# A change to a kernel

A Trainium2 kernel in raw Bass. Each change is traced through the code before it is run; then its result is given, and at the end why.

## The inputs

From the reference program:

~~~python
D_MODEL = 1024
BATCH = 1
SEQ = 256
DEPTH = 1
DEC_BATCH = 8
DEC_SEQ = 8
PAST_LEN = 2048
PAGE_SIZE = 128
N_META = 16
HEAD_DIM = 64
A_WIDTH = D_MODEL // 2
A_HEADS = A_WIDTH // HEAD_DIM
B_WIDTH = D_MODEL // 2
B_HEADS = B_WIDTH // HEAD_DIM
W_LORA = 64
A_LORA = 64
G_LORA = 128
A_PROJ = 3 * A_WIDTH + W_LORA + A_LORA + G_LORA
B_PROJ = 3 * B_WIDTH + B_HEADS
P_TOTAL = A_PROJ + B_PROJ + 2 * D_MODEL
N_GROUPS = 4
EXP_PER_GROUP = 8
N_EXPERTS = N_GROUPS * EXP_PER_GROUP
TOP_K_IN_GROUP = 2
EXPERT_FF = D_MODEL // 4
Q_BLOCK = 128
RMS_EPS = 1e-6
GN_EPS = 64e-5
NEG_INF = -1e30
kernel_name = 'rwkv7_fox_gated_hier_moe_step'
~~~

The reference program's inputs, by name, type and shape:

~~~text
x_prompt: float32 [1, 256, 1024]
x_sample: float32 [8, 8, 1024]
cache_k: float32 [1, 160, 128, 8, 64]
cache_v: float32 [1, 160, 128, 8, 64]
cache_logf: float32 [1, 160, 128, 8]
state_rwkv: float32 [1, 8, 8, 64, 64]
state_shift: float32 [1, 8, 1792]
page_table: int32 [8, 16]
meta_tokens: float32 [16, 1024]
ln1_w: float32 [1, 1024]
w_in: float32 [1, 1024, 5384]
rwkv_mu: float32 [1, 1792]
rwkv_w0: float32 [1, 512]
rwkv_w2: float32 [1, 64, 512]
rwkv_a0: float32 [1, 512]
rwkv_a2: float32 [1, 64, 512]
rwkv_g2: float32 [1, 128, 512]
rwkv_k_k: float32 [1, 512]
rwkv_k_a: float32 [1, 512]
rwkv_r_k: float32 [1, 8, 64]
rwkv_lnx_w: float32 [1, 512]
rwkv_lnx_b: float32 [1, 512]
fox_q_norm: float32 [1, 64]
fox_k_norm: float32 [1, 64]
fox_f_bias: float32 [1, 8]
proj_a: float32 [1, 512, 1024]
proj_b: float32 [1, 512, 1024]
w_out: float32 [1, 1024, 1024]
ln2_w: float32 [1, 1024]
router_grp: float32 [1, 1024, 4]
router_exp: float32 [1, 1024, 32]
exp_w1: float32 [1, 32, 1024, 256]
exp_w3: float32 [1, 32, 1024, 256]
exp_w2: float32 [1, 32, 256, 1024]
ln_f: float32 [1024]
~~~

## The kernel

This version passes the check below. Parts that the changes do not touch are left out, as marked.

~~~python
import math
import concourse.bass as bass
from concourse import mybir
from contextlib import ExitStack
DM, SEQ, NMETA, HD = 1024, 256, 16, 64
DB, DS = 8, 8
PAGE, NPAGES = 128, 16
AW = BW = DM // 2
NH = AW // HD
NPAIR = NH // 2
LORA, GL = 64, 128
AP_ = 3 * AW + 2 * LORA + GL
NG, EPG, FF = 4, 8, 256
NE = NG * EPG
LP = NMETA + SEQ
NS = DB * DS
T = LP + NS
P = 128
KT = DM // P
ROWS = [P, P, T - 2 * P]
NT = len(ROWS)
ATILES = AP_ // P
ZC = 1 + LP + DB * (1 + DS)
TW = NT * P
# ... lines 25 to 28 left out
RMS_EPS, GN_EPS, NEG = 1e-6, 64e-5, -1e30
SLOTS, SLOT = 8, 2048
CAP = 32
QE = P // CAP
NQD = NE // QE
MAXOV = 2 * (T - NMETA) // (CAP + 1)
MU, W0, A0, KK, KA, RK, LNW, LNB = (0, ATILES, ATILES + 4, ATILES + 8, ATILES + 12, ATILES + 16,
# ... lines 36 to 39 left out
        self.eng, self.sem, self.n, self.at = eng, sem, 0, 0
# ... lines 41 to 47 left out
class Space:
    def __init__(self, tensor, lo, hi):
        self.t, self.at, self.hi = tensor, lo, hi
    def __call__(self, *shape, parts=P):
        n = math.prod(shape)
        assert self.at + n <= self.hi, (self.at, n, self.hi)
        v = self.t[0:parts, self.at:self.at + n]
        self.at += n
        if len(shape) > 1:
            names = [f"d{i}" for i in range(len(shape))]
            v = v.rearrange(f"p ({' '.join(names)}) -> p {' '.join(names)}",
                            **{a: s for a, s in zip(names[1:], shape[1:])})
        return v
# ... lines 61 to 63 left out
def build(nc, A, O):
    f32, i32 = mybir.dt.float32, mybir.dt.int32
    ALU, ACT, AX = mybir.AluOpType, mybir.ActivationFunctionType, mybir.AxisListType
    add, sub, mult, vmax, vmin = ALU.add, ALU.subtract, ALU.mult, ALU.max, ALU.min
    ctx = ExitStack()
    sems = {}
    def S(name):
        if name not in sems:
            sems[name] = nc.alloc_semaphore(name=name)
        return sems[name]
# ... lines 74 to 77 left out
    with ctx:
        NF = 53000
        arena = ctx.enter_context(nc.sbuf_tensor("arena", [P, NF], f32))
        pt_row = ctx.enter_context(nc.sbuf_tensor("pt_row", [1, DB * NPAGES], i32))
        pt_col = ctx.enter_context(nc.sbuf_tensor("pt_col", [P, 1], i32))
        bank = [ctx.enter_context(nc.psum_tensor(f"bank{i}", [P, 512], f32)) for i in range(8)]
        slot = [arena[:, i * SLOT:(i + 1) * SLOT] for i in range(SLOTS)]
        full = [S(f"slot_full{i}") for i in range(SLOTS + 7)]
        keep = Space(arena, SLOTS * SLOT, NF)
        ident = keep(P)
        ones = keep(P)
        headones = keep(P)
        tri_tok = keep(P)
        n_st, n_ts, m_si = (keep(NT, CH) for _ in range(3))
# ... lines 92 to 98 stand in the diff
        obT = keep(NPAIR, T)
        q_all = keep(DB, NPAIR, 2 * DS)
        knT = keep(NPAIR, NS)
        newmask = keep(DB, NH, DS, parts=DS)
        base = keep.at
# ... lines 104 to 109 left out
        za = sp1(ATILES, ZC)
# ... lines 111 to 137 left out
        def page_numbers(sp, s, b):
            return [sp.value_load(pt_row[0:1, bass.ds(b * NPAGES + 4 * (s % 4) + n, 1)], min_val=0,
                                  max_val=A["ck"].shape[0] - 1) for n in range(4)]
        def load_pages(sp, s, pages):
            src = A["ck"] if s < 4 else A["cv"]
# ... lines 143 to 158 stand in the diff
                sp.dma_start(xt[0:NMETA, 0, :], A["meta"]).then_inc(S("x_in0"), 16)
                sp.dma_start(xt[NMETA:P, 0, :], A["xp"][0:P - NMETA, :]).then_inc(S("x_in0"), 16)
                sp.dma_start(xt[:, 1, :], A["xp"][P - NMETA:2 * P - NMETA, :]).then_inc(S("x_in1"), 16)
                sp.dma_start(xt[0:NMETA, 2, :], A["xp"][2 * P - NMETA:SEQ, :]).then_inc(S("x_in2"), 16)
                sp.dma_start(xt[NMETA:ROWS[2], 2, :], A["xs"]).then_inc(S("x_in2"), 16)
                sp.dma_start(lnb, ln_row[0, :].partition_broadcast(P)).then_inc(S("ln_in"), 16)
                for c, pair in enumerate(zslots):
                    for half, s in enumerate(pair):
                        sp.dma_start(slot[s], A["w_zb"][c, half]).then_inc(full[s], 16)
                for c, s in enumerate(aslots):
# ... lines 169 to 179 stand in the diff
                def mask(ap, pattern, op, fill, basev, cmul):
                    ch(nc.gpsimd.affine_select(out=ap, in_=ap, compare_op=op, fill=fill, base=basev,
                                               pattern=pattern, channel_multiplier=cmul))
                ch(nc.gpsimd.memset(ident, 0.0))
                mask(ident, [[-1, P]], ALU.not_equal, 1.0, 0, 1)
# ... lines 185 to 216 left out
                ch(nc.gpsimd.memset(tri_tok, 1.0))
                mask(tri_tok, [[1, P]], ALU.is_gt, 0.0, 0, -1)
# ... lines 219 to 224 stand in the diff
                pool.sem_inc(S("masks_ready"), 1)
                pool.wait_ge(S("lf_ready"), 1)
                out = S("out_done")
                for dst, dst_s, src in ((O["lf_p"], O["lf_s"], lf),):
                    nc.gpsimd.dma_start(dst[0:P, :], src[:, 0, :]).then_inc(out, 16)
                    nc.gpsimd.dma_start(dst[P:2 * P, :], src[:, 1, :]).then_inc(out, 16)
                    nc.gpsimd.dma_start(dst[2 * P:LP, :], src[0:NMETA, 2, :]).then_inc(out, 16)
                    nc.gpsimd.dma_start(dst_s, src[NMETA:ROWS[2], 2, :]).then_inc(out, 16)
                pool.wait_ge(S("cn_ready"), 1)
                nc.gpsimd.dma_start(A["cn_dram"], cn_tm[NMETA:ROWS[2], :]).then_inc(S("cn_out"), 16)
                pool.wait_ge(S("cn_out"), 16)
                nc.gpsimd.dma_start(cn8, A["cn_dram"].rearrange("(b t) h -> t b h", t=DS)).then_inc(S("cn_in"), 16)
# ... lines 237 to 386 left out
            def _(dve):
# ... lines 388 to 458 left out
                for e in range(2):
                    src = qkT[e * HD:(e + 1) * HD, 0:4, LP:T].rearrange("p g (b t) -> p b g t", b=DB)
# ... lines 461 to 481 left out
            def _(sp):
                pass
# ... lines 484 to 578 left out
        sp3 = Space(arena, base + ATILES * ZC, NF)
        low = Space(arena, base, base + ATILES * ZC)
        gate = sp3(NPAIR, T)
        bonus = sp3(NPAIR, T)
        ar = sp3(5, NPAIR, TW)
# ... lines 584 to 589 stand in the diff
        lora = sp3(2, AW)
        reset = bonus[:, 0, :]
        f4 = lambda a: a.rearrange("p g t -> p (g t)")
        dv = diff.rearrange("p j t -> p (j t)")
        tmp, pex, pin = (dv[:, i * NPAIR * T:(i + 1) * NPAIR * T].rearrange("p (g t) -> p g t", g=NPAIR)
                         for i in range(3))
        AL, BE, KA_, RH, VV = range(5)
# ... lines 597 to 696 stand in the diff
                    ch(nc.vector.scalar_tensor_tensor(out=pex[:, g, :], in0=ar[:, RH, g, 0:T],
# ... lines 698 to 715 stand in the diff
                dve.wait_ge(S("pex_ready"), 1)
                ch(nc.vector.tensor_tensor(arT(AL), kkr, pex, mult))
# ... lines 718 to 757 left out
        with nc.Block("rwkv_pairs") as block:
            @block.sync
            def _(sp):
                for g in range(NPAIR):
                    for b in range(DB):
                        sp.dma_start(stin[hs[b % 2], g, b // 2, :].rearrange("p (h k) -> p h k", h=2),
                                     A["state"][b, 2 * g:2 * g + 2].rearrange("h v k -> v h k"))\
                            .then_inc(S(f"w_state{g}"), 16)
                for g in range(NPAIR):
                    sp.wait_ge(S("w_so_sb"), g + 1)
                    for b in range(DB):
# ... lines 769 to 774 stand in the diff
                                 soutp[hs[g % 2], g // 2, :].rearrange("p (h k) -> p h k", h=2)).then_inc(S("w_out"), 16)
                sp.wait_ge(S("w_out"), 16 * (NPAIR * DB + NPAIR))
# ... lines 777 to 801 left out
            def _(pe):
# ... lines 803 to 807 left out
                def prepare(g):
# ... lines 809 to 816 left out
                    b0 = 2 + 2 * (g % 2)
# ... lines 818 to 935 left out
                for c in range(NCH):
# ... lines 937 to 946 left out
                    for src, val, first in ((ke_tm, v_tm, True), (be_tm, um, False)):
                        if not first:
                            pe.wait_ge(S("w_um"), c + 1)
                        for g in range(NPAIR):
                            for h in range(2):
                                mm = mm_(bank[0][hs[h], g * P + h * HD:g * P + h * HD + HD], src[r, g, j, hs[h]],
# ... lines 953 to 959 stand in the diff
                            for i in range(4):
# ... lines 961 to 973 left out
            def _(act):
                cp = lambda out, in_, **k: nc.scalar.activation(out, in_, ACT.Copy, **k)
# ... lines 976 to 990 left out
                for n in (2, 3, 4):
                    for g in range(NPAIR):
                        act.wait_ge(S("w_lx"), NPAIR * (n - 1) + g + 1)
                        act.wait_ge(S("w_ly"), NPAIR * (n - 1) + g + 1)
                        cp(nn[:, g].rearrange("p h j c -> p (h j c)"), bank[2 * g][:, 0:192]).then_inc(S("w_lx_sb"), 1)
                for g in range(NPAIR):
                    act.wait_ge(S("w_s0T"), g + 1)
                    cp(s0c[:, g].rearrange("p b v -> p (b v)"), bank[2 * g][:, :]).then_inc(S("w_s0_sb"), 1)
                wv = wt.rearrange("p g j (i c) -> p (g j) i c", i=4)
                act.wait_ge(S("w_wt"), 1)
                for i in (2, 3):
                    cp(wv[:, :, i, :], bank[i][:, 0:384].rearrange("p (a c) -> p a c", c=CH)).then_inc(S("w_wt_sb"), 1)
                for g in range(NPAIR):
                    act.wait_ge(S("w_x"), g + 1)
                    cp(um[:, g], b3(4 + g)).then_inc(S("w_x_sb"), 1)
                for g in range(NPAIR):
                    act.wait_ge(S("w_os"), g + 1)
# ... lines 1008 to 1013 stand in the diff
                act.wait_ge(S("w_sp_ps"), 1)
                cp(soutp.rearrange("p q t -> p (q t)"), bank[4][:, 0:2 * P]).then_inc(S("w_sp_sb"), 1)
# ... lines 1016 to 1097 left out
        oo = low(NPAIR, T)
        osq = low(NPAIR, T)
# ... lines 1100 to 1119 left out
        pTn = sp5(NH * DS, parts=DS)
        vnew = sp5(2, BW, parts=DS)
# ... lines 1122 to 1131 stand in the diff
                ch(nc.gpsimd.affine_select(out=tri_key, in_=tri_key, compare_op=ALU.is_gt, fill=0.0, base=0,
                                           pattern=[[-1, P]], channel_multiplier=1))
                ch(nc.gpsimd.affine_select(out=after, in_=tri_key, compare_op=ALU.is_ge, fill=0.0, base=NPAGES - 1,
# ... lines 1135 to 1143 left out
            @block.tensor
            def _(pe):
# ... lines 1146 to 1162 stand in the diff
                for g in range(NPAIR):
                    dve.wait_ge(S("om_ps"), g + 1)
# ... lines 1165 to 1185 stand in the diff
        cache_fills = [kneed(DB - 1, m) for m in range(4)] + [first_fill[4 + m] + 64 for m in range(4)]
        def page_load(eng, dst, src, page, sem):
# ... lines 1188 to 1193 stand in the diff
                for b in range(1, DB):
                    for m in range(4):
                        pages = [sp.value_load(pt_row[0:1, b * NPAGES + 4 * m + n:b * NPAGES + 4 * m + n + 1])
                                 for n in range(4)]
# ... lines 1198 to 1203 stand in the diff
                for n in range(4, SLOTS):
                    sp.wait_ge(S("pv_ps"), 4 * (DB - 1) + n - 3)
                    sp.dma_start(slot[n], merge_load(n)).then_inc(full[n], 16)
# ... lines 1207 to 1317 left out
            def _(act):
# ... lines 1319 to 1332 left out
                for b in range(DB):
# ... lines 1334 to 1336 left out
                    for i in range(5):
                        src, dst = ((bank[i][:, :].rearrange("p (n k) -> p n k", k=32), pp[:, :, 32 * i:32 * i + 32])
# ... lines 1339 to 1348 left out
            def _(dve):
# ... lines 1350 to 1356 left out
                def turn_bias(b):
                    src = bass.AP(rsuf.tensor, rsuf.offset + b * NPAGES * NH, [rsuf.ap[0], [NH, NPAGES], [1, 32]])
# ... lines 1359 to 1413 left out
        retire()
# ... lines 1415 to 1426 stand in the diff
                sp.dma_start(xt6[0:NMETA, 0, :], A["meta"]).then_inc(S("xr_in"), 16)
                sp.dma_start(xt6[NMETA:P, 0, :], A["xp"][0:P - NMETA, :]).then_inc(S("xr_in"), 16)
# ... lines 1429 to 1473 stand in the diff
                                                  w[:, k % 2, half * 512:(half + 1) * 512],
                                                  start=(k == 0), stop=(k == KT - 1))
                            if k == KT - 1:
# ... lines 1477 to 1490 stand in the diff
                    pool.wait_ge(S("tg_sb"), 2 * d + 2)
                    nc.gpsimd.tensor_tensor(mT[:, d, :], tga[:, d % 2, :], tgb[:, d % 2, :], add)\
                        .then_inc(S("m_ready"), 1)
# ... lines 1494 to 1506 stand in the diff
                    for half in range(2):
                        c = slice(half * 512, (half + 1) * 512)
                        dve.wait_ge(S("ho_ps"), 2 * i + half + 1)
                        nc.vector.tensor_tensor(h2[0:r, i, c], bank[2 * i + half][0:r, :], xt6[0:r, i, c], add)
# ... lines 1511 to 1536 left out
            def _(sp):
                sp.dma_start(lnb2, ln_row[1, :].partition_broadcast(P)).then_inc(S("ln2_in"), 16)
                sp.dma_start(wr, A["w_r"]).then_inc(S("wr_in"), 16)
                for part in (1, 2):
                    for j in range(QE):
                        expert_load(sp, 0, part, j)
            @block.gpsimd
            def _(pool):
                ch = Chain(pool, S("route_pool"))
                for i in range(8):
                    ch(nc.gpsimd.memset(desc[:, i:i + 1], float(EPG - i)))
                ch(nc.gpsimd.iota(iot, pattern=[[1, P]], base=0, channel_multiplier=0,
                                  allow_small_or_imprecise_dtypes=True))
                ch(nc.gpsimd.memset(one32, 1.0))
                ch(nc.gpsimd.memset(tokmask, 1.0))
                for pat, b, m in (([[P, NT]], -NMETA, 1), ([[-P, NT]], T - 1, -1)):
                    ch(nc.gpsimd.affine_select(out=tokmask, in_=tokmask, compare_op=ALU.is_ge, fill=0.0, base=b,
                                               pattern=pat, channel_multiplier=m))
                pool.sem_inc(S("rconst"), 1)
# ... lines 1556 to 1700 left out
        hT = sp9(2, P)
        yg = sp9(DM)
        osel, oselw = (sp9(NT, P) for _ in range(2))
        ofull = full[12:15]
        ow = wslot[12:15]
        efills = [mfills[s] + 32 if s < SLOTS else 0 for s in range(3 * QE)]
        OVQ = 3
        used = ("w13a_used", "w13b_used")
        ybank = (0, 1, 2, 3, 6, 7)
        with nc.Block("moe") as block:
            @block.sync
            def _(sp):
                for q in range(1, NQD):
                    for part in range(3):
                        sp.wait_ge(S(used[part] if part < 2 else "y_ps"), q if part < 2 else 2 * q)
                        for j in range(QE):
                            expert_load(sp, q, part, j)
                    if q == OVQ - 1:
                        n_pass = sp.value_load(np_i[0:1, 0:1], min_val=1, max_val=MAXOV)
                        with sp.Fori(0, n_pass) as p:
                            e = sp.value_load(gop_i[0:1, bass.ds(p, 1)], min_val=0, max_val=NE - 1)
                            sp.wait_ge(S("o_free"), p + 1)
                            for part in range(3):
                                sp.dma_start(ow[part], A["w_exp"][bass.ds(e, 1), part]
                                             .rearrange("a p n -> (a p) n")).then_inc(ofull[part], 16)
            @block.tensor
            def _(pe):
# ... lines 1728 to 1741 left out
                def hidden(q):
# ... lines 1743 to 1745 left out
                    for k in range(KT):
                        part = k // 4
# ... lines 1748 to 1966 left out
            def _(sp):
                sp.dma_start(lnb2, ln_row[2, :].partition_broadcast(P)).then_inc(S("lnf_in"), 16)
                sp.wait_ge(S("y_ready"), 1)
                sp.dma_start(O["y_p"][0:P - NMETA, :], x2[NMETA:P, 0, :]).then_inc(S("y_out"), 16)
                sp.wait_ge(S("y_ready"), 2)
                sp.dma_start(O["y_p"][P - NMETA:2 * P - NMETA, :], x2[:, 1, :]).then_inc(S("y_out"), 16)
                sp.wait_ge(S("y_ready"), 3)
                sp.dma_start(O["y_p"][2 * P - NMETA:SEQ, :], x2[0:NMETA, 2, :]).then_inc(S("y_out"), 16)
                sp.dma_start(O["y_s"], x2[NMETA:ROWS[2], 2, :]).then_inc(S("y_out"), 16)
                sp.wait_ge(S("y_out"), 64)
            @block.scalar
            def _(act):
                for i, n in enumerate(ROWS):
                    nc.scalar.activation(jk[0:n, i, :], h2[0:n, i, :], ACT.Square,
                                         accum_out=ss[0:n, i:i + 1]).then_inc(S("ss3"), 1)
                act.wait_ge(S("ms3"), 1)
                nc.scalar.activation(rt, ms, ACT.Sqrt).then_inc(S("rt3"), 1)
            @block.vector
            def _(dve):
                ch = Chain(dve, S("final_dve"))
                dve.wait_ge(S("ss3"), 3)
                nc.vector.tensor_scalar(ms, ss, 1.0 / DM, RMS_EPS, mult, add).then_inc(S("ms3"), 1)
                dve.wait_ge(S("rt3"), 1)
                ch(nc.vector.reciprocal(rstd, rt))
                dve.wait_ge(S("lnf_in"), 16)
                for i, n in enumerate(ROWS):
                    nc.vector.scalar_tensor_tensor(out=x2[0:n, i, :], in0=h2[0:n, i, :], scalar=rstd[0:n, i:i + 1],
                                                   in1=lnb2[0:n, :], op0=mult, op1=mult).then_inc(S("y_ready"), 1)
def kernel(**inputs):
# ... lines 1996 to 2004 left out
    w_gate = w_in[:, g0:].reshape(KT, P, 2, DM // P, P).transpose(3, 1, 0, 2, 4)
    pa = x["proj_a"][0].reshape(4, P, DM // (2 * P), 2, P)
    pb = x["proj_b"][0].reshape(4, P, DM // (2 * P), 2, P)
    w_proj = _np.stack([pa, pb]).transpose(3, 2, 4, 0, 1, 5)
# ... lines 2009 to 2037 left out
    A, O, maps = {}, {}, {}
# ... lines 2039 to 2041 left out
        A[n] = nc.dram_tensor("in_" + n, a.shape, _mybir.dt.from_np(a.dtype), kind="ExternalInput").ap()
    for n, s in outs.items():
        O[n] = nc.dram_tensor("out_" + n, s, _mybir.dt.float32, kind="ExternalOutput").ap()
    A["cn_dram"] = nc.dram_tensor("cn_dram", (NS, NH), _mybir.dt.float32, kind="Internal").ap()
# ... lines 2046 to 2054 left out
~~~

## The check

Each version is built for the chip and then run in the instruction-level simulator with its race detector on. The run must end, and the outputs must be finite and agree with the reference within bounds. A version can fail by a data race, a semaphore race, a deadlock, NaN or inf, wrong values, a read of memory that it has not written, or a refusal by the build. The simulator fills memory that was never written with NaN and refuses most reads of bytes that still belong to an earlier tile. The race detector takes semaphore waits and drains, with what follows from them, as order. Queue order serves between TensorE's matmuls and transposes, except in the row-tile case below; on another engine it does not order a compute instruction's write after an earlier compute instruction's read, whatever the distance. It also counts as data races, when nothing orders them, two engines on one PSUM bank and 32-partition quadrant, reads included; two matmuls from different row tiles of one tiling mode into one bank and quadrant; and two Pool instructions in which different Q7 cores both read or both write the same 16 partitions, the cores being counted from each operand's start partition. A wait on an engine's compute instruction covers its earlier compute instructions. Most reads of SBUF or PSUM bytes last written under another tensor's name are refused, padding included.

## Change 1, to the kernel above

~~~diff
--- before.py
+++ after.py
@@ -92,7 +92,7 @@
         cm4 = keep(4)
         ident32 = keep(CH)
         prm = keep(NPRM)
-        lfb = keep(P)
+        half_bc = keep(P)
         small = keep(256)
         mark_x = keep.at
         xnT = keep(KT, T)
@@ -143,16 +143,26 @@
             for n in range(4):
                 sp.dma_start(slot[s][:, n * BW:(n + 1) * BW],
                              src[bass.ds(pages[n], 1)].rearrange("a p n -> (a p) n")).then_inc(full[s], 16)
+        gates_dram = nc.dram_tensor("gates_dram", (2 * (DM // P), P, T), f32, kind="Internal").ap()
+        NGT = 2 * (DM // P)
+        GT_PRE, GT_PAIRS = 10, 12
+        stage = [arena[:, NF - (2 - i) * T:NF - (1 - i) * T] for i in range(2)]
         def merge_load(n):
-            if n >= 12:
-                return A["w_out"][n - 12]
-            dd, part = divmod(n, 3)
-            return A["w_proj"][dd] if part == 2 else A["w_gate"][2 * dd + part]
+            return A["w_proj"][n] if n < 4 else A["w_out"][n - 4]
+        def gate_mm(pe, j, b, ks):
+            n, a = divmod(j, 2)
+            if a == 0 and ks[0] == 0:
+                pe.wait_ge(full[n], first_fill[n])
+            w = slot[n].rearrange("p (k a n) -> p k a n", k=KT, a=2)
+            for k in ks:
+                mm = nc.tensor.matmul(bank[b][:, 0:T], w[:, k, a, :], xnT[:, k, :], start=(k == 0), stop=(k == KT - 1))
+            return mm
         def expert_load(sp, q, part, j):
             s = QE * part + j
             sp.dma_start(wslot[s], A["w_exp"][QE * q + j, part]).then_inc(full[s], 16)
         zslots = [(0, 1), (2, 3), (4, 5)]
         aslots = [6, 7, 0, 1, 2, 3, 4]
+        first_fill = [16 * (2 + (s in aslots)) if s < 6 else 32 for s in range(SLOTS)]
         with nc.Block("proj") as block:
             @block.sync
             def _(sp):
@@ -169,11 +179,13 @@
                     if s < 6:
                         sp.wait_ge(S("zb_ps"), 3 * (s // 2) + 3)
                     sp.dma_start(slot[s], A["w_za"][c]).then_inc(full[s], 16)
+                for s in (5, 6, 7, 0, 1, 2, 3, 4):
+                    if s == 5:
+                        sp.wait_ge(S("zb_ps"), 9)
+                    else:
+                        sp.wait_ge(S("za_ps"), 2 * aslots.index(s) + 2)
+                    sp.dma_start(slot[s], A["w_gate"][s]).then_inc(full[s], 16)
                 sp.wait_ge(S("pt_in"), 32)
-                for s in (5, 6, 7, 0, 1, 2, 3, 4):
-                    if s != 5:
-                        sp.wait_ge(S("za_ps"), 2 * aslots.index(s) + 2)
-                    load_pages(sp, s, page_numbers(sp, s, 0))
             @block.gpsimd
             def _(pool):
                 ch = Chain(pool, S("pool_self"))
@@ -219,6 +231,9 @@
                 ch(nc.gpsimd.memset(headones, 0.0))
                 ch(nc.gpsimd.memset(headones[0:HD, 0:HD], 1.0))
                 ch(nc.gpsimd.memset(headones[HD:P, HD:P], 1.0))
+                ch(nc.gpsimd.memset(half_bc, 0.0))
+                for i in range(4):
+                    mask(half_bc.rearrange("p (e d) -> p e d", e=2), [[-16, 2], [0, HD]], ALU.not_equal, 1.0, -32 * i, 1)
                 ch(nc.gpsimd.memset(newmask, 0.0))
                 mask(newmask, [[0, DB], [0, NH], [1, DS]], ALU.is_ge, NEG, 0, -1)
                 ch(nc.gpsimd.memset(q_all, 0.0))
@@ -584,6 +599,7 @@
         pend = sp3(NPAIR, NCH + DB)
         mark3 = sp3.at
         diff = sp3(ATILES, ZC - 1)
+        DIFF = {12: 0, 13: 1, 4: 2, 5: 3, 6: 4, 7: 5, 0: 6, 1: 7, 2: 8, 3: 9, 8: 10, 9: 11, 10: 12, 11: 13}
         kraw, sg, av, cs = (sp3(NPAIR, T) for _ in range(4))
         kkr = sp3(NPAIR, T)
         z12, z13, thw, sgl = (sp3(T) for _ in range(4))
@@ -597,100 +613,171 @@
         arT = lambda i: ar[:, i, :, 0:T]
         def split(ap):
             return ap[:, 0:LP], ap[:, LP:T].rearrange("p (b t) -> p b t", b=DB)
+        strip = lambda g: slice(32 * g, 32 * g + 32)
+        head_cols = headones[:, 0:P:4]
+        kn8 = z13
         with nc.Block("rwkv_pre") as block:
             @block.sync
             def _(sp):
                 sp.dma_start(lora, A["lora"]).then_inc(S("lora_in"), 16)
+                for j in range(GT_PRE):
+                    sp.wait_ge(S("gt_sb"), j + 1)
+                    sp.dma_start(gates_dram[j], stage[j % 2]).then_inc(S(f"gt_out{j % 2}"), 16)
+                    if j % 2:
+                        s = j // 2
+                        load_pages(sp, s, page_numbers(sp, s, 0))
+                for i in range(2):
+                    sp.wait_ge(S(f"gt_out{i}"), 16 * (GT_PRE // 2))
             @block.gpsimd
             def _(pool):
                 ch = Chain(pool, S("pre_pool"))
-                nc.gpsimd.memset(ar, 0.0).then_inc(S("ar_zero"), 1)
                 ch(nc.gpsimd.memset(reset, 1.0))
                 ch(nc.gpsimd.memset(reset[:, 0:LP:CH], 0.0))
                 ch(nc.gpsimd.memset(reset[:, LP:T:DS], 0.0))
                 pool.sem_inc(S("reset_ready"), 1)
+                ch(nc.gpsimd.memset(ar.rearrange("p a g t -> p (a g) t")[:, :, T:TW], 0.0))
+                dv4 = diff[:, DIFF[8]:DIFF[8] + 4, :]
+                ch(nc.gpsimd.tensor_tensor(dv4, za[:, 8:12, 0:ZC - 1], za[:, 8:12, 1:ZC], sub))
+                for g in range(NPAIR):
+                    mu = prm[:, MU + 8 + g:MU + 9 + g]
+                    ch(nc.gpsimd.tensor_scalar(dv4[:, g, :], dv4[:, g, :], mu, None, mult))
+                    op, os_ = split(ar[:, VV, g, 0:T])
+                    ch(nc.gpsimd.tensor_tensor(op, dv4[:, g, 0:LP], za[:, 8 + g, 1:1 + LP], add))
+                    ch(nc.gpsimd.tensor_tensor(
+                        os_, dv4[:, g, LP:ZC - 1].rearrange("p (b t) -> p b t", t=DS + 1)[:, :, 1:],
+                        za[:, 8 + g, 1 + LP:ZC].rearrange("p (b t) -> p b t", t=DS + 1)[:, :, 1:], add))
+                pool.sem_inc(S("v_ready"), 1)
             @block.tensor
             def _(pe):
+                def gate_tile(j):
+                    if j >= 2:
+                        pe.wait_ge(S("gt_sb"), j - 1)
+                    gate_mm(pe, j, 6 + j % 2, range(KT)).then_inc(S("gt_ps"), 1)
+                gate_tile(0)
                 pe.wait_ge(S("lora_in"), 16)
                 pe.wait_ge(S("th_ready"), 1)
                 for g in range(NPAIR):
                     nc.tensor.matmul(bank[g][:, 0:T], lora[0:LORA, 0, g * P:(g + 1) * P], thw[0:LORA, :],
                                      start=True, stop=True).then_inc(S("w_ps"), 1)
                 for g in range(NPAIR):
-                    nc.tensor.matmul(bank[4 + g][:, 0:T], lora[LORA:P, 0, g * P:(g + 1) * P], z12[LORA:P, :],
+                    if g >= 2:
+                        pe.wait_ge(S("sg_sb"), g - 1)
+                    nc.tensor.matmul(bank[(4 + g) % 6][:, 0:T], lora[LORA:P, 0, g * P:(g + 1) * P], z12[LORA:P, :],
                                      start=True, stop=True).then_inc(S("a_ps"), 1)
+                gate_tile(1)
                 pe.wait_ge(S("sgl_ready"), 1)
-                pe.wait_ge(S("sg_sb"), 4)
-                for g in range(NPAIR):
-                    nc.tensor.matmul(bank[g][:, 0:T], lora[:, 1, g * P:(g + 1) * P], sgl,
+                for g in range(NPAIR):
+                    pe.wait_ge(S("sg_sb" if g < 2 else "a_sb"), 3 + g if g < 2 else g - 1)
+                    nc.tensor.matmul(bank[2 + g][:, 0:T], lora[:, 1, g * P:(g + 1) * P], sgl,
                                      start=True, stop=True).then_inc(S("g_ps"), 1)
+                pe.wait_ge(S("a_sb"), 3)
+                pe.wait_ge(S("kk_sq"), 1)
+                for g in range(NPAIR):
+                    mm = nc.tensor.matmul(bank[0][strip(g), 0:T], head_cols, tmp[:, g, :], start=True, stop=True)
+                mm.then_inc(S("kn_ps"), 1)
+                gate_tile(2)
+                gate_tile(3)
+                pe.wait_ge(S("kn_rc"), 1)
                 pe.wait_ge(S("a_sb"), 4)
-                pe.wait_ge(S("kk_sq"), 1)
-                for g in range(NPAIR):
-                    nc.tensor.matmul(bank[4 + g][:, 0:T], headones, tmp[:, g, :], start=True, stop=True)\
-                        .then_inc(S("kn_ps"), 1)
+                pe.wait_ge(S("gate_sb"), 3)
+                for g in range(NPAIR):
+                    nc.tensor.matmul(bank[1 + g][:, 0:T], half_bc[strip(g), :], kn8[strip(g), :], start=True, stop=True)\
+                        .then_inc(S("kb_ps"), 1)
+                gate_tile(4)
                 pe.wait_ge(S("rkk_ready"), 1)
                 pe.wait_ge(S("gate_sb"), 4)
                 for g in range(NPAIR):
-                    nc.tensor.matmul(bank[g][:, 0:T], headones, pex[:, g, :], start=True, stop=True)\
+                    if g >= 2:
+                        pe.wait_ge(S("kk_done"), g - 1)
+                    nc.tensor.matmul(bank[(5, 0, 1, 2)[g]][:, 0:T], headones, pex[:, g, :], start=True, stop=True)\
                         .then_inc(S("bon_ps"), 1)
+                for j in range(5, GT_PRE):
+                    gate_tile(j)
             @block.scalar
             def _(act):
+                def gate_out(j):
+                    act.wait_ge(S("gt_ps"), j + 1)
+                    if j >= 2:
+                        act.wait_ge(S(f"gt_out{j % 2}"), 16 * (j // 2))
+                    nc.scalar.activation(stage[j % 2], bank[6 + j % 2][:, 0:T], ACT.Copy).then_inc(S("gt_sb"), 1)
                 act.wait_ge(S("z12_ready"), 2)
                 nc.scalar.activation(thw[0:LORA, :], z12[0:LORA, :], ACT.Tanh).then_inc(S("th_ready"), 1)
                 nc.scalar.activation(sgl, z13, ACT.Sigmoid).then_inc(S("sgl_ready"), 1)
+                gate_out(0)
                 for g in range(NPAIR):
                     act.wait_ge(S("w_ps"), g + 1)
                     nc.scalar.activation(sg[:, g, :], bank[g][:, 0:T], ACT.Sigmoid, bias=prm[:, W0 + g:W0 + g + 1])\
                         .then_inc(S("sg_sb"), 1)
                 for g in range(NPAIR):
                     act.wait_ge(S("a_ps"), g + 1)
-                    nc.scalar.activation(av[:, g, :], bank[4 + g][:, 0:T], ACT.Sigmoid,
+                    nc.scalar.activation(av[:, g, :], bank[(4 + g) % 6][:, 0:T], ACT.Sigmoid,
                                          bias=prm[:, A0 + g:A0 + g + 1]).then_inc(S("a_sb"), 1)
-                act.wait_ge(S("kkr_ready"), 1)
-                nc.scalar.activation(tmp, kkr, ACT.Square).then_inc(S("kk_sq"), 1)
+                act.wait_ge(S("k_ready"), 1)
+                for g in range(NPAIR):
+                    mm = nc.scalar.activation(tmp[:, g, :], kraw[:, g, :], ACT.Square, scale=prm[:, KK + g:KK + g + 1])
+                mm.then_inc(S("kk_sq"), 1)
+                for g in range(NPAIR):
+                    mm = nc.scalar.activation(kkr[:, g, :], kraw[:, g, :], ACT.Copy, scale=prm[:, KK + g:KK + g + 1])
+                mm.then_inc(S("kkr_ready"), 1)
+                gate_out(1)
                 for g in range(NPAIR):
                     act.wait_ge(S("g_ps"), g + 1)
-                    nc.scalar.activation(gate[:, g, :], bank[g][:, 0:T], ACT.Copy).then_inc(S("gate_sb"), 1)
+                    nc.scalar.activation(gate[:, g, :], bank[2 + g][:, 0:T], ACT.Copy).then_inc(S("gate_sb"), 1)
                 act.wait_ge(S("kn_ready"), 1)
-                nc.scalar.activation(tmp, tmp, ACT.Sqrt).then_inc(S("kn_rt"), 1)
+                nc.scalar.activation(kn8, kn8, ACT.Sqrt).then_inc(S("kn_rt"), 1)
+                gate_out(2)
+                gate_out(3)
                 act.wait_ge(S("cs_ready"), 1)
-                act.wait_ge(S("bonus_ready"), 1)
+                act.wait_ge(S("rkk_ready"), 1)
                 nc.scalar.activation(pin, cs, ACT.Exp, scale=DECAY).then_inc(S("pin_ready"), 1)
+                gate_out(4)
+                act.wait_ge(S("bon_ps"), 4)
                 nc.scalar.activation(pex, sg, ACT.Exp, scale=-DECAY).then_inc(S("pex_ready"), 1)
                 nc.scalar.activation(cs, cs, ACT.Exp, scale=-DECAY).then_inc(S("p_ready"), 1)
+                for j in range(5, GT_PRE):
+                    gate_out(j)
             @block.vector
             def _(dve):
                 ch = Chain(dve, S("pre_dve"))
-                ch(nc.vector.tensor_tensor(diff, za[:, :, 0:ZC - 1], za[:, :, 1:ZC], sub))
+                def differ(j, n):
+                    ch(nc.vector.tensor_tensor(diff[:, DIFF[j]:DIFF[j] + n, :], za[:, j:j + n, 0:ZC - 1],
+                                               za[:, j:j + n, 1:ZC], sub))
                 def shifted(j, out):
                     op, os_ = split(out)
                     mu = prm[:, MU + j:MU + j + 1]
-                    nc.vector.scalar_tensor_tensor(out=op, in0=diff[:, j, 0:LP], scalar=mu, in1=za[:, j, 1:1 + LP],
+                    d = diff[:, DIFF[j], :]
+                    nc.vector.scalar_tensor_tensor(out=op, in0=d[:, 0:LP], scalar=mu, in1=za[:, j, 1:1 + LP],
                                                    op0=mult, op1=add)
                     return nc.vector.scalar_tensor_tensor(
-                        out=os_, in0=diff[:, j, LP:ZC - 1].rearrange("p (b t) -> p b t", t=DS + 1)[:, :, 1:], scalar=mu,
+                        out=os_, in0=d[:, LP:ZC - 1].rearrange("p (b t) -> p b t", t=DS + 1)[:, :, 1:], scalar=mu,
                         in1=za[:, j, 1 + LP:ZC].rearrange("p (b t) -> p b t", t=DS + 1)[:, :, 1:], op0=mult, op1=add)
+                differ(12, 2)
                 shifted(12, z12).then_inc(S("z12_ready"), 1)
                 shifted(13, z13).then_inc(S("z12_ready"), 1)
+                differ(4, 4)
                 for g in range(NPAIR):
                     ch(shifted(4 + g, kraw[:, g, :]))
-                for g in range(NPAIR):
-                    ch(nc.vector.tensor_scalar(kkr[:, g, :], kraw[:, g, :], prm[:, KK + g:KK + g + 1], None, mult))
-                dve.wait_ge(S("ar_zero"), 1)
+                dve.wait_ge(S("z12_ready"), 2)
+                dve.sem_inc(S("k_ready"), 1)
+                differ(0, 4)
                 for g in range(NPAIR):
                     ch(shifted(g, ar[:, RH, g, 0:T]))
-                    ch(shifted(8 + g, ar[:, VV, g, 0:T]))
-                dve.sem_inc(S("kkr_ready"), 1)
                 dve.wait_ge(S("reset_ready"), 1)
                 dve.wait_ge(S("sg_sb"), 4)
                 for g in range(NPAIR):
                     ch(nc.vector.tensor_tensor_scan(cs[:, g, :], reset, sg[:, g, :], 0.0, mult, add))
                 ch(nc.vector.tensor_tensor(sg, cs, sg, sub))
                 dve.sem_inc(S("cs_ready"), 1)
+                dve.wait_ge(S("kn_ps"), 1)
+                dve.wait_ge(S("sgl_ready"), 1)
+                nc.vector.tensor_scalar(kn8, bank[0][:, 0:T], 1e-24, None, vmax).then_inc(S("kn_ready"), 1)
                 dve.wait_ge(S("a_sb"), 4)
+                dve.wait_ge(S("v_ready"), 1)
                 for g in range(NPAIR):
                     ch(nc.vector.tensor_scalar(pin[:, g, :], av[:, g, :], 1.0, prm[:, KA + g:KA + g + 1], sub, mult))
+                dve.wait_ge(S("kn_rt"), 1)
+                nc.vector.reciprocal(kn8, kn8).then_inc(S("kn_rc"), 1)
+                dve.wait_ge(S("kkr_ready"), 1)
                 ch(nc.vector.scalar_tensor_tensor(out=f4(kraw), in0=f4(pin), scalar=1.0, in1=f4(kraw),
                                                   op0=add, op1=mult))
                 for g in range(NPAIR):
@@ -698,18 +785,15 @@
                                                       scalar=prm[:, RK + g:RK + g + 1], in1=kraw[:, g, :],
                                                       op0=mult, op1=mult))
                 dve.sem_inc(S("rkk_ready"), 1)
-                dve.wait_ge(S("kn_ps"), 4)
-                for g in range(NPAIR):
-                    ch(nc.vector.tensor_scalar(tmp[:, g, :], bank[4 + g][:, 0:T], 1e-24, None, vmax))
-                dve.sem_inc(S("kn_ready"), 1)
+                for g in range(NPAIR):
+                    dve.wait_ge(S("kb_ps"), g + 1)
+                    nc.vector.tensor_tensor(kkr[:, g, :], bank[1 + g][:, 0:T], kkr[:, g, :], mult)\
+                        .then_inc(S("kk_done"), 1)
+                dve.wait_ge(S("kk_done"), NPAIR)
+                ch(nc.vector.tensor_tensor(av, av, kkr, mult))
                 for g in range(NPAIR):
                     dve.wait_ge(S("bon_ps"), g + 1)
-                    ch(nc.vector.tensor_tensor(bonus[:, g, :], bank[g][:, 0:T], ar[:, VV, g, 0:T], mult))
-                dve.sem_inc(S("bonus_ready"), 1)
-                dve.wait_ge(S("kn_rt"), 1)
-                ch(nc.vector.reciprocal(f4(tmp), f4(tmp)))
-                ch(nc.vector.tensor_tensor(kkr, kkr, tmp, mult))
-                ch(nc.vector.tensor_tensor(av, av, kkr, mult))
+                    ch(nc.vector.tensor_tensor(bonus[:, g, :], bank[(5, 0, 1, 2)[g]][:, 0:T], ar[:, VV, g, 0:T], mult))
                 dve.wait_ge(S("pin_ready"), 1)
                 ch(nc.vector.tensor_tensor(arT(BE), av, pin, mult))
                 ch(nc.vector.tensor_tensor(arT(KA_), kraw, pin, mult))
@@ -769,6 +853,11 @@
                         sp.dma_start(O["rw_s"][b, 2 * g:2 * g + 2].rearrange("h v k -> v h k"),
                                      sout[hs[b % 2], g, b // 2, :].rearrange("p (h k) -> p h k", h=2))\
                             .then_inc(S("w_out"), 16)
+                for n, j in enumerate(range(GT_PRE, GT_PAIRS)):
+                    sp.wait_ge(S("w_gt_sb"), n + 1)
+                    sp.dma_start(gates_dram[j], stage[1]).then_inc(S("w_gt_out"), 16)
+                load_pages(sp, GT_PRE // 2, page_numbers(sp, GT_PRE // 2, 0))
+                sp.wait_ge(S("w_gt_out"), 16 * (GT_PAIRS - GT_PRE))
                 sp.wait_ge(S("w_sp_sb"), 1)
                 for g in range(NPAIR):
                     sp.dma_start(O["rw_p"][2 * g:2 * g + 2].rearrange("h v k -> v h k"),
@@ -953,7 +1042,13 @@
                                          val[r, g, j, hs[h]], start=first and g == 0,
                                          stop=not first and g == NPAIR - 1)
                     mm.then_inc(S("w_sp"), 1)
+                    if c < 8:
+                        n, q = divmod(c, 4)
+                        mm = gate_mm(pe, GT_PRE + n, 2 + n, range(2 * q, 2 * q + 2))
+                        if q == 3:
+                            mm.then_inc(S("w_gt"), 1)
                 pe.wait_ge(S("w_s"), NCH)
+                pe.wait_ge(S("w_gt_sb"), GT_PAIRS - GT_PRE)
                 for g in range(NPAIR):
                     for j in range(NT):
                         for h in range(2):
@@ -1008,6 +1103,11 @@
                     cp(ar[:, AL, g, LP:T], bank[5][:, 0:NS]).then_inc(S("w_os_sb"), 1)
                     act.wait_ge(S("w_so"), g + 1)
                     cp(sout[:, g].rearrange("p q t -> p (q t)"), bank[6][:, :]).then_inc(S("w_so_sb"), 1)
+                for n in range(GT_PAIRS - GT_PRE):
+                    act.wait_ge(S("w_gt"), n + 1)
+                    if n:
+                        act.wait_ge(S("w_gt_out"), 16 * n)
+                    cp(stage[1], bank[2 + n][:, 0:T]).then_inc(S("w_gt_sb"), 1)
                 act.wait_ge(S("w_or"), NCH)
                 for g in range(NPAIR):
                     cp(ar[:, AL, g, 0:LP], bank[4 + g][:, P:P + LP]).then_inc(S("w_o1_sb"), 1)
@@ -1122,10 +1222,25 @@
         mx, nm, sums, rs = (sp5(n) for n in (5, 1, 5, 2))
         after = sp5(P)
         assert mark3 <= mark_const
+        ovs = Space(arena, mark3, NF)(T)
+        NPOST = NGT - GT_PAIRS
         with nc.Block("rwkv_post") as block:
+            @block.sync
+            def _(sp):
+                for n in range(NPOST):
+                    j = GT_PAIRS + n
+                    sp.wait_ge(S("p_gt_sb"), n + 1)
+                    sp.dma_start(gates_dram[j], stage[j % 2]).then_inc(S(f"p_gt_out{j % 2}"), 16)
+                    if j % 2:
+                        load_pages(sp, j // 2, page_numbers(sp, j // 2, 0))
+                for i in range(2):
+                    sp.wait_ge(S(f"p_gt_out{i}"), 16 * (NPOST // 2))
             @block.gpsimd
             def _(pool):
                 ch = Chain(pool, S("post_pool"))
+                for g in range(NPAIR):
+                    ch(nc.gpsimd.tensor_scalar(bonus[:, g, :], bonus[:, g, :], prm[:, LNB + g:LNB + g + 1], None, add))
+                pool.sem_inc(S("bonus_b"), 1)
                 nc.gpsimd.indirect_dma_start(lfg, None, A["clf"], bass.IndirectOffsetOnAxis(ap=pt_col[:, 0:1], axis=0))\
                     .then_inc(S("lfg_in"), 16)
                 ch(nc.gpsimd.memset(tri_key, 1.0))
@@ -1146,17 +1261,39 @@
                 for g in range(NPAIR):
                     nc.tensor.matmul(bank[g][:, 0:T], headones, oT(g), start=True, stop=True)\
                         .then_inc(S("om_ps"), 1)
+                def gate_tile(j):
+                    n = j - GT_PAIRS
+                    if n >= 2:
+                        pe.wait_ge(S("p_gt_sb"), n - 1)
+                    gate_mm(pe, j, 6 + j % 2, range(KT)).then_inc(S("p_gt"), 1)
+                gate_tile(GT_PAIRS)
                 for g in range(NPAIR):
                     pe.wait_ge(S("osq_ready"), g + 1)
-                    nc.tensor.matmul(bank[4 + g][:, 0:T], headones, osq[:, g, :], start=True, stop=True)\
-                        .then_inc(S("ov_ps"), 1)
+                    mm = nc.tensor.matmul(bank[4][strip(g), 0:T], head_cols, osq[:, g, :], start=True, stop=True)
+                mm.then_inc(S("ov_ps"), 1)
+                gate_tile(GT_PAIRS + 1)
+                pe.wait_ge(S("ov_rc"), 1)
+                for g in range(NPAIR):
+                    nc.tensor.matmul(bank[g][:, 0:T], half_bc[strip(g), :], ovs[strip(g), :], start=True, stop=True)\
+                        .then_inc(S("ob_ps"), 1)
+                for j in range(GT_PAIRS + 2, NGT):
+                    gate_tile(j)
             @block.scalar
             def _(act):
+                def gate_out(j):
+                    n = j - GT_PAIRS
+                    act.wait_ge(S("p_gt"), n + 1)
+                    if n >= 2:
+                        act.wait_ge(S(f"p_gt_out{j % 2}"), 16 * (n // 2))
+                    nc.scalar.activation(stage[j % 2], bank[6 + j % 2][:, 0:T], ACT.Copy).then_inc(S("p_gt_sb"), 1)
                 for g in range(NPAIR):
                     act.wait_ge(S("oc_ready"), g + 1)
                     nc.scalar.activation(osq[:, g, :], oo[:, g, :], ACT.Square).then_inc(S("osq_ready"), 1)
+                gate_out(GT_PAIRS)
                 act.wait_ge(S("ov_ready"), 1)
-                nc.scalar.activation(osq, osq, ACT.Sqrt).then_inc(S("ort_ready"), 1)
+                nc.scalar.activation(ovs, ovs, ACT.Sqrt).then_inc(S("ort_ready"), 1)
+                for j in range(GT_PAIRS + 1, NGT):
+                    gate_out(j)
             @block.vector
             def _(dve):
                 ch = Chain(dve, S("post_dve"))
@@ -1165,21 +1302,20 @@
                     nc.vector.scalar_tensor_tensor(out=oo[:, g, :], in0=bank[g][:, 0:T], scalar=-1.0 / HD, in1=oT(g),
                                                    op0=mult, op1=add).then_inc(S("oc_ready"), 1)
                 dve.wait_ge(S("oc_ready"), 4)
-                for g in range(NPAIR):
-                    dve.wait_ge(S("ov_ps"), g + 1)
-                    ch(nc.vector.tensor_scalar(osq[:, g, :], bank[4 + g][:, 0:T], 1.0 / HD, GN_EPS, mult, add))
-                dve.sem_inc(S("ov_ready"), 1)
+                dve.wait_ge(S("ov_ps"), 1)
+                nc.vector.tensor_scalar(ovs, bank[4][:, 0:T], 1.0 / HD, GN_EPS, mult, add).then_inc(S("ov_ready"), 1)
                 dve.wait_ge(S("ort_ready"), 1)
-                ch(nc.vector.reciprocal(f4(osq), f4(osq)))
-                ch(nc.vector.tensor_tensor(oo, oo, osq, mult))
-                for g in range(NPAIR):
-                    ch(nc.vector.tensor_scalar(oo[:, g, :], oo[:, g, :], prm[:, LNW + g:LNW + g + 1],
-                                               prm[:, LNB + g:LNB + g + 1], mult, add))
+                nc.vector.reciprocal(ovs, ovs).then_inc(S("ov_rc"), 1)
+                for g in range(NPAIR):
+                    dve.wait_ge(S("ob_ps"), g + 1)
+                    ch(nc.vector.scalar_tensor_tensor(out=oo[:, g, :], in0=oo[:, g, :],
+                                                      scalar=prm[:, LNW + g:LNW + g + 1], in1=bank[g][:, 0:T],
+                                                      op0=mult, op1=mult))
+                dve.wait_ge(S("bonus_b"), 1)
                 ch(nc.vector.tensor_tensor(oo, oo, bonus, add))
                 ch(nc.vector.tensor_tensor(gate, gate, oo, mult))
         retire()
         valid = ident.rearrange("p (g c) -> p g c", g=NPAIR)[:, :, 0:2 * DS]
-        first_fill = [16 * (1 + (s in aslots)) if s < 6 else 16 for s in range(SLOTS)]
         vpool = [S(f"v_full{m}") for m in range(4)]
         kneed = lambda b, m: first_fill[m] + 64 * (b + 1)
         vneed = lambda b, m: (vpool[m], 64 * b) if b else (full[4 + m], first_fill[4 + m] + 64)
@@ -1188,6 +1324,8 @@
             eng.dma_start(dst, src[bass.ds(page, 1)].rearrange("a p n -> (a p) n")).then_inc(sem, 16)
         def page_part(s, n):
             return s[:, n * BW:(n + 1) * BW]
+        gsb = Space(arena, base + ATILES * ZC + NPAIR * T, NF)(NGT, T)
+        gates_in = nc.alloc_semaphore(name="gates_in")
         with nc.Block("cache") as block:
             @block.sync
             def _(sp):
@@ -1198,6 +1336,8 @@
                         sp.wait_ge(S("kT_done"), 4 * (b - 1) + m + 1)
                         for n in range(4):
                             page_load(sp, page_part(slot[m], n), A["ck"], pages[n], full[m])
+                sp.wait_ge(S("sco_ps"), DB - 1)
+                sp.dma_start(gsb, gates_dram.rearrange("j p t -> p j t")).then_inc(gates_in, 16)
                 for n in range(4):
                     sp.wait_ge(S("kT_done"), 4 * (DB - 1) + n + 1)
                     sp.dma_start(slot[n], merge_load(n)).then_inc(full[n], 16)
@@ -1415,12 +1555,12 @@
         sp6 = Space(arena, base + ATILES * ZC + NPAIR * T, NF)
         h2 = sp6(NT, DM)
         mark6 = sp6.at
+        sp6.at += NGT * T - NT * DM
         mT = sp6(KT, T)
         xt6 = sp6(NT, DM)
-        sga, sgb, tga, tgb = (sp6(2, T) for _ in range(4))
-        mfills = cache_fills
+        tga, tgb = (sp6(2, T) for _ in range(2))
+        mfills = [f + 16 for f in cache_fills]
         ND = DM // P
-        WO = 12
         with nc.Block("merge") as block:
             @block.sync
             def _(sp):
@@ -1429,45 +1569,32 @@
                 sp.dma_start(xt6[:, 1, :], A["xp"][P - NMETA:2 * P - NMETA, :]).then_inc(S("xr_in"), 16)
                 sp.dma_start(xt6[0:NMETA, 2, :], A["xp"][2 * P - NMETA:SEQ, :]).then_inc(S("xr_in"), 16)
                 sp.dma_start(xt6[NMETA:ROWS[2], 2, :], A["xs"]).then_inc(S("xr_in"), 16)
-                for n in range(SLOTS, WO + 4):
-                    dd, part = divmod(n - SLOTS, 3)
-                    sp.wait_ge(S("mg_ps"), 8 * dd + (2, 6, 8)[part])
-                    sp.dma_start(slot[n % SLOTS], merge_load(n)).then_inc(full[n % SLOTS], 16)
                 for j in range(QE):
-                    dd, part = divmod(SLOTS + j, 3)
-                    sp.wait_ge(S("mg_ps"), 8 * dd + (2, 6, 8)[part])
+                    sp.wait_ge(S("mg_ps"), 4 * j + 4)
                     expert_load(sp, 0, 0, j)
             @block.tensor
             def _(pe):
-                def have(n):
-                    pe.wait_ge(full[n % SLOTS], mfills[n % SLOTS] + 16 * (n // SLOTS + 1))
                 for d in range(ND):
-                    b0 = 4 * (d % 2)
-                    n = 3 * (d // 2) + d % 2
-                    have(n)
-                    if d >= 2:
-                        pe.wait_ge(S("sgm_sb"), 2 * (d - 2) + 2)
-                        pe.wait_ge(S("tg_sb"), 2 * (d - 2) + 2)
-                    w = slot[n % SLOTS].rearrange("p (k a n) -> p k a n", k=KT, a=2)
-                    for a in range(2):
-                        for k in range(KT):
-                            mm = nc.tensor.matmul(bank[b0 + a][:, 0:T], w[:, k, a, :], xnT[:, k, :],
-                                                  start=(k == 0), stop=(k == KT - 1))
-                        mm.then_inc(S("mg_ps"), 1)
-                    n = 3 * (d // 2) + 2
-                    have(n)
-                    w = slot[n % SLOTS].rearrange("p (d a k n) -> p d a k n", d=2, a=2, k=4)
+                    b0 = 2 * (d % 4)
+                    n = d // 2
+                    if d % 2 == 0:
+                        pe.wait_ge(full[n], mfills[n])
+                    if d >= 4:
+                        pe.wait_ge(S("tg_sb"), 2 * (d - 4) + 2)
+                    w = slot[n].rearrange("p (d a k n) -> p d a k n", d=2, a=2, k=4)
                     for a, src in enumerate((gate, obT)):
                         for k in range(4):
-                            mm = nc.tensor.matmul(bank[b0 + 2 + a][:, 0:T], w[:, d % 2, a, k, :], src[:, k, :],
+                            mm = nc.tensor.matmul(bank[b0 + a][:, 0:T], w[:, d % 2, a, k, :], src[:, k, :],
                                                   start=(k == 0), stop=(k == 3))
                         mm.then_inc(S("mg_ps"), 1)
-                pe.wait_ge(S("m_ready"), ND)
+                pe.wait_ge(S("m_ready"), ND - 1)
                 for k in range(KT):
-                    n = WO + k // 2
+                    n = 4 + k // 2
                     if k % 2 == 0:
-                        have(n)
-                    w = slot[n % SLOTS].rearrange("p (k n) -> p k n", k=2)
+                        pe.wait_ge(full[n], mfills[n])
+                    if k == KT - 1:
+                        pe.wait_ge(S("m_ready"), ND)
+                    w = slot[n].rearrange("p (k n) -> p k n", k=2)
                     for i, r in enumerate(ROWS):
                         for half in range(2):
                             mm = nc.tensor.matmul(bank[2 * i + half][0:r, :], mT[:, k, i * P:i * P + r],
@@ -1477,14 +1604,10 @@
                                 mm.then_inc(S("ho_ps"), 1)
             @block.scalar
             def _(act):
+                act.wait_ge(gates_in, 16)
                 for d in range(ND):
-                    b0 = 4 * (d % 2)
-                    if d >= 2:
-                        act.wait_ge(S("tg_sb"), 2 * (d - 2) + 2)
-                    for a, sgx in enumerate((sga, sgb)):
-                        act.wait_ge(S("mg_ps"), 4 * d + a + 1)
-                        nc.scalar.activation(sgx[:, d % 2, :], bank[b0 + a][:, 0:T], ACT.Sigmoid)\
-                            .then_inc(S("sgm_sb"), 1)
+                    nc.scalar.activation(gsb[:, 2 * d:2 * d + 2, :], gsb[:, 2 * d:2 * d + 2, :], ACT.Sigmoid)\
+                        .then_inc(S("sgm_sb"), 1)
             @block.gpsimd
             def _(pool):
                 for d in range(ND):
@@ -1494,13 +1617,13 @@
             @block.vector
             def _(dve):
                 for d in range(ND):
-                    b0 = 4 * (d % 2)
+                    b0 = 2 * (d % 4)
                     if d >= 2:
                         dve.wait_ge(S("m_ready"), d - 1)
-                    for a, (sgx, tgx) in enumerate(((sga, tga), (sgb, tgb))):
-                        dve.wait_ge(S("sgm_sb"), 2 * d + a + 1)
-                        dve.wait_ge(S("mg_ps"), 4 * d + 2 + a + 1)
-                        nc.vector.tensor_tensor(tgx[:, d % 2, :], bank[b0 + 2 + a][:, 0:T], sgx[:, d % 2, :], mult)\
+                    dve.wait_ge(S("sgm_sb"), d + 1)
+                    for a, tgx in enumerate((tga, tgb)):
+                        dve.wait_ge(S("mg_ps"), 2 * d + a + 1)
+                        nc.vector.tensor_tensor(tgx[:, d % 2, :], bank[b0 + a][:, 0:T], gsb[:, 2 * d + a, :], mult)\
                             .then_inc(S("tg_sb"), 1)
                 dve.wait_ge(S("xr_in"), 80)
                 for i, r in enumerate(ROWS):
~~~

### Trace

1. Hunks, in order.
 - `lfb` becomes `half_bc`, the same size.
 - New `gates_dram`, `stage` (last 2T floats of the arena) and `gate_mm`; `merge_load` is reduced to 8 pieces; `first_fill` moves up.
 - proj SP loads `w_gate` into slots 0-7 instead of pages.
 - Pool builds `half_bc`.
 - rwkv_pre: banks reassigned, gate tiles on banks 6/7, strip sums, V on Pool, `DIFF` map.
 - rwkv_pairs: gate tiles 10, 11 on banks 2, 3.
 - rwkv_post: tiles 12-15, `ovs`, `half_bc` broadcast.
 - cache: gates reloaded into `gsb`.
 - merge: one fill per slot, `mfills = [f + 16 for f in cache_fills]`, the second round of merge loads removed.

2. `half_bc`: the mask fills 1.0 where p - 16e - 32i = 0, so row 32i serves columns 0-63 and row 32i+16 serves columns 64-127. `head_cols = headones[:, 0:P:4]` has 16 columns of head 0, then 16 of head 1, so strip rows 0 and 16 hold the two sums. These agree.

3. Are the gate fills counted correctly? Slots 0-4 get zb, za and gate (48), slot 5 gets zb and gate (32), slots 6 and 7 get za and gate (32). `first_fill` gives 48, 32, 32. Slot 5 waits `zb_ps` 9, the others wait `za_ps`, so old weights are read before being overwritten. `pt_in` is still waited on SP before any `page_numbers`.

4. rwkv_pre PSUM.
 - The a matmuls use banks 4, 5, 0, 1. Banks 0 and 1 were written from row tile 0 and are now written from row tile 64. `pe.wait_ge(S("sg_sb"), g - 1)` puts ACT's read, hence the first matmul, before each.
 - g tiles use banks 2-5: `sg_sb` 3, 4, then `a_sb` 1, 2.
 - kn uses bank 0 after `a_sb` 3; its four strips are four quadrants with K=128, one row tile.
 - kb uses banks 1-4 after `a_sb` 4 and `gate_sb` 3; each K=32 row tile has its own bank.
 - bon uses banks 5, 0, 1, 2 after `gate_sb` 4, `kn_rc`, `kk_done` 1, 2.
 Every reuse has its reader behind a wait.

5. rwkv_pre aliases, with ZC-1 = 344 and T = 336. `tmp` covers floats 0-1343 of `diff`, `pex` 1344-2687, `pin` 2688-4031. `tmp` meets j = 12, 13, 4, 5, closed by `k_ready`, which follows `z12_ready` 2 and the chained shifts. `pin` meets j = 8 and 9, which Pool uses; `dve.wait_ge(S("v_ready"), 1)` precedes it. `kn8` is `z13`, whose sigmoid read is covered by `sgl_ready`. `kraw` is rewritten only after `kkr_ready`, which also covers the Square. ACT's `pin` write waits `rkk_ready`, and its `pex` write waits `bon_ps` 4.

6. Can rwkv_pre lock up? ACT's `gate_out(1)` needs `gt_ps` 2, which PE gives after the a matmuls; those need only `sg_sb`. `kn_ready` needs `kn_ps`, which PE issues before `gate_tile(2)`. PE's `gate_tile(4)` needs `gt_sb` 3; ACT reaches `gate_out(2)` right after `kn_rt`, and its `gt_out0` 16 comes from SP. Nothing in that chain points back.

7. Stage and pages: for odd j, SP waits `gt_sb` j+1, so both tiles of slot j//2 are finished before its pages load. Pages load for slots 0-4 here, 5 in pairs, 6 and 7 in post (j = 13, 15). ACT rewrites a stage half only after `gt_out` 16*(j//2), with one store outstanding per semaphore. Whether `stage`, the top 2T floats, stays clear of sp3 and sp5 tensors depends on sizes left out.

8. rwkv_pairs: chunk c = 0..7 gives n = c//4, q = c%4, so k pairs 0-1 to 6-7 accumulate in bank 2, then 3. PE waits `w_gt_sb` 2 before its tail. The other users of banks 2 and 3 during the chunk loop lie in left-out lines.

9. rwkv_post: `ovs` goes through `ov_ps`, `ov_ready`, `ort_ready`, `ov_rc`, then `ob_ps`. Banks 0-3 were read by DVE before `ov_rc`. The algebra oo*LNW + (bonus + LNB) is the old one, with `bonus_b` waited. Where Pool's constants lie relative to `ovs` is not printed.

10. merge data order: d uses banks 2*(d%4) and +1; d >= 4 waits `tg_sb` 2(d-4)+2. `ho` writes banks 0-5 after `m_ready` 7; d = 7 holds banks 6, 7. `h2` overlays gates 0-9 (3072 of 5376 floats, d up to 4). DVE at d = 7 waits `m_ready` 6, which through Pool proves the reads through d = 5 are done. `expert_load` for j waits `mg_ps` 4j+4, the count after both d that use slot j. These hold.

11. The removed merge loads, followed through the counts. Before, cache loaded merge pieces 0-7, one per slot, and merge loaded pieces 8-15, a second per slot. With C = `cache_fills[s]`, the semaphore stood at C + 32 before the first expert. The unchanged moe line is `efills = [mfills[s] + 32 if s < SLOTS else 0 for s in range(3 * QE)]`; with the old `mfills` = C it gave C + 32, exactly the prior fills. For s >= 8 it gives 0, also the prior fills, so its meaning is the base before any expert.

12. After the change, cache still gives one merge fill per slot (`slot[n], merge_load(n)` for n = 0..3 and 4..7) and merge gives none. `full[s]` stands at C + 16. `mfills` = C + 16 is right for merge, but `efills` becomes C + 48, which is 32 above the real base. Numbers for slot 0: C = 48 + 64*8 = 560; after merge 576; after expert group q = 0, 592; `efills[0]` = 608.

13. Is there a later fill that could reach the wait? In moe, SP loads q = 1 part 0 only after `sp.wait_ge(S(used[part] ...), q ...)`, that is `w13a_used` >= 1, which can come only once group 0's weights were used. The PE wait itself is in left-out lines, but any wait of at least `efills[0]` for group 0 asks for 608 or more (624 with its own fill) while 592 is the most that can arrive. For slots 8-11, whose base is 0, a group-0 wait must add 16 to wait at all, so the same expression asks 624 of slot 0. PE waits on SP and SP waits on PE.

14. Could `mfills` be rebound in between? The diff changes its only printed definition, and the printed `efills` line reads it; no printed line restores the count. Slots 4-7 are short in the same way.

15. Weighing: the rwkv blocks order their new accesses where printed, with left-out overlaps only possible trouble. The expert count is off by 32 on every schedule, so the forecast is that the run reaches the expert block and stops there, with PE and SP waiting on each other.

Verdict before the run: it deadlocks (chance of passing: 7 in 100).

### Result

The version deadlocked.

~~~text
DeadlockException: Deadlock detected!
simulate(): machine quiescent with 50 timeline(s) still parked — deadlock:
  core 0 I-10494: parked on SemWait { wait: SyncWait { sync_type: semaphore, id: 116, ant_name: Some("w13b_used"), wait_mode: sem_ge_imm, wait_value: Some(1), wait_reg: None }, receive_overhead_ns: 8 }
  core 0 I-10697: parked on SemWait { wait: SyncWait { sync_type: semaphore, id: 145, ant_name: Some("sig_ready"), wait_mode: sem_ge_imm, wait_value: Some(1), wait_reg: None }, receive_overhead_ns: 7 }
[cut]
~~~

## Trying a fix

Steps 11 to 13 found this. `w13b_used` at least 1 and `sig_ready` at least 1 are first increments owed by group 0; the cut message omits PE's wait. Merge now adds no fill, so `efills` must equal `mfills[s]`; merge's own base is right. Slots 4-7 are mended too.

~~~diff
--- before.py
+++ after.py
@@ -1827,5 +1827,5 @@
         ofull = full[12:15]
         ow = wslot[12:15]
-        efills = [mfills[s] + 32 if s < SLOTS else 0 for s in range(3 * QE)]
+        efills = [mfills[s] if s < SLOTS else 0 for s in range(3 * QE)]
         OVQ = 3
         used = ("w13a_used", "w13b_used")
~~~

For slot 0 the base becomes 576 and group 0 raises the semaphore to 592, the count that the likely wait of base plus 16 asks; slots 4-7 follow the same rule. Earlier blocks ran far enough to reach the experts. The remaining risk is a value error or an overlap in left-out lines that the deadlock hid, and it weighs less than the exact count. Chance of passing: 87 in 100.

The patched version passed the check.

The run confirms that the stall came from the kept + 32, and the patch cures it: `efills` is again the true base, with no added wait and nothing of the change given up. The patched version was not run on a chip. That both waits in the message are "first increments owed by group 0" is a guess at left-out lines. The forecast's base plus 16 rests on them too. No other printed line needs mending.

## Why change 1 failed

The rule is arithmetic from the code: a wait never ends if the increments that can arrive without it fall short of its count; a later fill that itself depends on that wait does not help. Before the change, the 32 that `efills` adds was 16 from cache's merge load and 16 from merge's second round. The change counts the first 16 in `mfills` already and removes the second. A chip would hang too (not run); the Trainium skill's page Debugging Trainium Hangs names unsatisfiable semaphore waits as a cause.

The trace in hindsight. Steps 11 and 12 decided it; their 560, 576, 592 and 608 recount correctly.

Step 13 holds: 592 is the most that can arrive for slot 0, and the stall is there. The parked wait on `w13b_used` is not that of SP, the only printed one: SP cannot pass `w13a_used` >= 1 and go on to its q = 1 part-0 loads, which would bring slot 0 to 608, before group 0's weights are used. The stall is then at part 0, slot 0, before slots 4 to 7, where step 14 saw the same shortage.

Its 624 was a guess at a left-out PE wait. Steps 7, 8 and 9 left overlaps open in left-out lines; the patched version keeps those lines and passed, so the check found none there.

To carry over. When a change removes or moves DMA fills of a shared slot, recount every later threshold derived from the fill count, including unchanged lines that add a constant to it, against the increments that can still arrive before each wait ends.
